# A change to a kernel

A Trainium2 kernel in raw Bass. Each change is traced through the code before it is run; then its result is given, and at the end why.

## The inputs

From the reference program:

~~~python
D_MODEL = 1024
BATCH = 1
SEQ = 256
DEPTH = 2
CHUNK = 64
N_MIXERS = 2
HEAD_SIZE = 64
N_HEADS = D_MODEL // HEAD_SIZE
D_FF = 4 * D_MODEL
CONV_WIDTH = 3
D_DECAY_LORA = 64
D_AAA_LORA = 64
D_MV_LORA = 32
D_GATE_LORA = 160
N_CONV_LAYERS = (DEPTH + 1) // 2
N_RWKV_LAYERS = DEPTH // 2
N_VRES = max(N_RWKV_LAYERS - 1, 0)
N_MOD = 6
NORM_EPS = 1e-6
GN_EPS = 64e-5
Q_BLOCK = 128
HEAD_DIM = 64
A_HEADS = D_MODEL // HEAD_DIM
A_KV_HEADS = 4
IDX_HEADS = 8
IDX_DIM = 64
TOPK_MAX = 256
B_HEADS = D_MODEL // HEAD_DIM
D_FF_2 = 4 * D_MODEL
ROPE_THETA = 10000.0
EPS = 1e-6
N_A = DEPTH // 2
N_B = DEPTH - N_A
A_Q = A_HEADS * HEAD_DIM
A_KV = A_KV_HEADS * HEAD_DIM
A_QI = IDX_HEADS * IDX_DIM
A_IN = A_Q + 2 * A_KV + A_QI + IDX_DIM + IDX_HEADS
A_SPLITS = [A_Q, A_Q + A_KV, A_Q + 2 * A_KV, A_Q + 2 * A_KV + A_QI, A_Q + 2 * A_KV + A_QI + IDX_DIM]
B_QK = B_HEADS * HEAD_DIM
B_KV_IN = 2 * B_QK + B_HEADS
_drawn_inputs = setup_inputs
def setup_inputs(seed=0):
    out = dict(first_inputs(seed))
    for name, value in second_inputs(seed + 1).items():
        if name != "x":
            out[name + "_2"] = value
    return out
def setup_inputs(seed=0):
    import zlib
    import numpy as np
    out = dict(_drawn_inputs(seed))
    spreads = {}
    factors = {'rw_w1': 6.603,
     'rw_w2': 5.769,
     'rw_a0': 2.797,
     'rw_a1': 3.127,
     'rw_a2': 2.884,
     'rw_ln_w': 2.964,
     'rw_ln_b': 4.306,
     'g_kv_2': 29.45,
     'g_attn_b_2': 28.976,
     'g_mlp_2': 4.816,
     'g_final_2': 30.468}
    for name, (base, spread) in spreads.items():
        noise = np.random.default_rng([zlib.crc32(name.encode()), seed]).standard_normal(out[name].shape)
        drawn = base * np.exp(spread * noise) if base else spread * noise
        out[name] = __import__('jax').numpy.asarray(drawn.astype(out[name].dtype))
    for name, factor in factors.items():
        out[name] = (out[name] * factor).astype(out[name].dtype)
    return out
~~~

## The kernel

This version passes the check below. Parts that the changes do not touch are left out, as marked.

~~~python
from contextlib import ExitStack
import concourse.bass as bass
import numpy as np
from concourse import mybir
ALU = mybir.AluOpType
ACT = mybir.ActivationFunctionType
F32 = mybir.dt.float32
F32R = mybir.dt.float32r
AX_X = mybir.AxisListType.X
P = 128
SEQ = 256
D = 1024
KT = D // P
QT = SEQ // P
FF = 4 * D
GROUPS = FF // D
# ... lines 17 to 21 left out
UC = 256
UPD = D // UC
# ... lines 24 to 26 left out
RD, RA, RG = 64, 64, 160
# ... lines 28 to 32 left out
VEC_ADA_B, VEC_NORM_G, VEC_CONV_W, VEC_MU = 0, 96, 128, 152
VEC_W0, VEC_A0, VEC_KK, VEC_KA, VEC_RK, VEC_LNW, VEC_LNB = 200, 208, 216, 224, 232, 240, 248
VEC_C, VEC_FINAL, VEC_GA, VEC_GKV, VEC_GB, VEC_GMLP, VEC_GFIN = 256, 264, 272, 280, 288, 296, 312
N_VEC = 320
# ... lines 37 to 41 left out
CONST_COLS, CONST_AT = {}, [0]
# ... lines 43 to 82 left out
def build(nc, A, out):
    with ExitStack() as ctx:
        sems = {}
        def sem(name):
            if name not in sems:
                sems[name] = ctx.enter_context(nc.semaphore(name))
            return sems[name]
# ... lines 90 to 95 left out
        def at(name, shape, off, dt=F32):
            return nc.alloc_sbuf_tensor_at(name, shape, dt, offset=off)
        def new(name, shape, dt=F32):
            return at(name, shape, here(4 * int(np.prod(shape[1:]))), dt)
        FM = [P, KT, SEQ]
        FMB = 4 * KT * SEQ
        NSTAGE = 4
# ... lines 103 to 106 left out
        act_off = [here(FMB) for _ in range(4)]
        h_hi, h_lo, z_hi, z_lo = (at(n, FM, o, F32R) for n, o in zip(("h_hi", "h_lo", "z_hi", "z_lo"), act_off))
        tmp_off = top[0]
        tmp = new("tmp", FM)
        sq = new("sq", FM)
        r_off = [here(FMB) for _ in range(6)]
        scr_off = here(26 * 1024)
        part_cols = [CONST_AT[i + 1] - CONST_AT[i] for i in range(3)]
        const_off = [here(4 * part_cols[0])]
        const_off += [here(4 * max(part_cols[1:]))] * 2
        const = [at(f"const{i}", [P, n], o) for i, (n, o) in enumerate(zip(part_cols, const_off))]
        vecT = new("vecT", [P, N_VEC])
        mods = [new(f"mod{i}", [P, 48]) for i in range(2)]
# ... lines 120 to 125 stand in the diff
            return const[i][:, lo - CONST_AT[i]:hi - CONST_AT[i]]
        ident, mean_w, ones_w, head_ones, head_mean, rot_w = (c_(n) for n in ("ident", "mean", "ones", "head_ones", "head_mean", "rot"))
        level_t = c_("level_t").rearrange("p (j q) -> p j q", j=6)
        admit, causal = c_("admit"), c_("causal")
        PACK = P + SEQ
        KEYS = (P, SEQ)
# ... lines 132 to 141 stand in the diff
        PADT = SEQ + 2
        u_pad = at("u_pad", [P, KT, PADT], scr_off)
# ... lines 144 to 146 left out
        RW = [at(f"rw{i}", FM, r_off[i]) for i in range(6)]
# ... lines 148 to 154 left out
        lora_in_w, lora_in_a, lora_in_g = rw_c, rw_a, rw_v
# ... lines 156 to 210 left out
        acc = [ctx.enter_context(nc.psum_tensor(f"acc{i}", [P, 2, SEQ], F32)) for i in range(4)]
        un = [ctx.enter_context(nc.psum_tensor(f"un{i}", [P, 2, SEQ], F32)) for i in range(2)]
        stat_ps = ctx.enter_context(nc.psum_tensor("stat_ps", [P, 2, SEQ], F32))
        misc = ctx.enter_context(nc.psum_tensor("misc", [P, 2, SEQ], F32))
# ... lines 215 to 230 left out
        def cols(w, c0, n=UC, r0=0):
            return [(0, n, w[r0:r0 + D, c0:c0 + n].rearrange("(t p) n -> p t n", p=P))]
# ... lines 233 to 249 left out
        U_CONV_IN = add_dense(A["conv_w_in"][0], 3 * D)
        U_CONV_OUT = add_dense(A["conv_w_out"][0], D)
        U_MLP = [add_mlp(A["mlp_w1"][0], A["mlp_w2"][0])]
# ... lines 253 to 277 left out
        NU = len(units)
# ... lines 279 to 294 left out
        N_CONV, N_MLP0, N_RW, N_MLP1, N_FIN1, N_A, N_MLP2, N_B, N_MLP3, N_OUT = range(10)
        N_MLP = [N_MLP0, N_MLP1, N_MLP2, N_MLP3]
        H_BASE = {N_CONV: 0, N_MLP0: 8, N_MLP1: 16, N_A: 24, N_MLP2: 32, N_B: 40, "B_q": 48, N_MLP3: 56}
        H_ODD_ON_POOL = [H_BASE[n] for n in (N_A, N_MLP2, N_B, N_MLP3)]
        ROPE_USE = (0, 1, 2, 3, 5, 6, 7, 8)
        ROPE_KI, ROPE_QI, ROPE_K, ROPE_Q, N_ROPE = 0, 1, 3, 4, 8
        const_in, const_b_in, x_loaded, vec_loaded, lora_loaded, bf_loaded = (sem(n) for n in ("const_in", "const_b_in", "x_loaded", "vec_loaded", "lora_loaded", "bf_loaded"))
        landed = [sem(f"unit_landed{i}") for i in range(NSTAGE)]
        hi_made, lo_made, unit_done, un_free = (sem(n) for n in ("hi_made", "lo_made", "unit_done", "un_free"))
# ... lines 304 to 319 stand in the diff
            wkv_prepare += [("t1", j, 0), ("t1", j, 1), ("dx", j, 0), ("dx", j, 1)]
        WKV_CHAIN_AFTER = (0, 1, 2, 4, 6, 8, 10, 12, 14, 16, 18, 20)
        wkv_chain = [(step, c, c // 2) for c in range(CHUNKS) for step in ("rhs", "u", "sy")]
        WKV_STEPS = []
        for n, step in enumerate(wkv_prepare):
# ... lines 325 to 332 left out
        def wkv_steps(p):
            for step, j, h in WKV_STEPS:
                chain_step = step in ("rhs", "u", "sy")
# ... lines 336 to 358 stand in the diff
                    sp.dma_start(lora1[:, :, RD:RD + RA], A["rw_a1"][0].rearrange("(t p) n -> p t n", p=P)).then_inc(lora_loaded, 16)
                    sp.dma_start(lora1[:, :, RD + RA:], A["rw_g1"][0].rearrange("(t p) n -> p t n", p=P)).then_inc(lora_loaded, 16)
                    sp.dma_start(lora_w2[0:RD, :], A["rw_w2"][0]).then_inc(lora_loaded, 16)
                    sp.dma_start(lora_w2[RD:RD + RA, :], A["rw_a2"][0]).then_inc(lora_loaded, 16)
                    sp.dma_start(lora_g2a[:, :], A["rw_g2"][0, 0:P, :]).then_inc(lora_loaded, 16)
                    sp.dma_start(lora_g2b[:, :], A["rw_g2"][0, P:RG, :]).then_inc(lora_loaded, 16)
                if u == U_MLP[1] + UPD:
                    sp.wait_ge(sem("x_ready"), 8 * N_MLP1 + 8)
                    sp.dma_start(const[2][:], A["const_table"][:, CONST_AT[2]:]).then_inc(const_b_in, 16)
# ... lines 368 to 379 stand in the diff
            sp.dma_start(out_v, out_tok[:]).then_inc(sem("stored"), 16)
            sp.wait_ge(sem("stored"), 16)
        tp_done, x_ready = sem("tp_done"), sem("x_ready")
        sq_ready, stat_done, log_done, ms_ready, root_ready = (sem(n) for n in ("sq_ready", "stat_done", "log_done", "ms_ready", "root_ready"))
# ... lines 384 to 400 left out
        f_abs, f_exp, f_one, f_log, f_ready, f_bcast, cumk_ready, cumq_ready = (
# ... lines 402 to 411 stand in the diff
            chain = sem("pool_chain")
            count = [0]
            def link(ins):
# ... lines 415 to 454 stand in the diff
            for m in (b_bd, k_bd, v_bd, ar[0], ar[1]):
                ins = G.memset(m[:], 0.0)
# ... lines 457 to 474 left out
            def build_ar(p):
# ... lines 476 to 485 left out
                G.tensor_tensor(m[:, :, P:P + CHUNK], in_chunks(rw_r, p, 0, P), wc, ALU.mult).then_inc(sem("built"), 1)
            def gate_products(p):
                spread = lambda vec: vecT[:, vec + p:vec + p + 1].to_broadcast([P, SEQ])
                link(G.tensor_tensor(rw_c[:, p, :], rw_r[:, p, :], rw_k[:, p, :], ALU.mult))
                G.tensor_tensor(rw_c[:, p, :], rw_c[:, p, :], spread(VEC_RK), ALU.mult).then_inc(rk_ready, 1)
                if p == 0:
                    pool.wait_ge(lora2_out, 20)
# ... lines 493 to 498 stand in the diff
                        pool.wait_ge(sem("inv_ready"), 12 * p + 2)
                    else:
                        pool.wait_ge(sem("t1_done"), 10 * p + 2 * (j - 2))
                    G.tensor_tensor(n_m[(j - 1) % 2][:], n_t[:], level_t[:, j, :].unsqueeze(1).to_broadcast([P, CHUNKS, P]), ALU.mult)\
# ... lines 503 to 509 left out
            for step, j in GROUP_POOL:
                if step == "weigh":
                    pool.wait_ge(yc_ready, j + 1)
                    t = slice(*GN_GROUPS[j])
                    G.tensor_tensor(rw_k[:, t, :], y_wkv[:, t, :], rw_k[:, t, :], ALU.mult).then_inc(weighed, 1)
                elif step == "gate":
                    pool.wait_ge(bonus_shifted, j + 1)
                    t = slice(2 * j, 2 * j + 2)
                    G.tensor_tensor(rw_v[:, t, :], rw_v[:, t, :], g_wkv[:, t, :], ALU.mult).then_inc(bonus_gated, 1)
                else:
# ... lines 520 to 522 left out
                    G.tensor_tensor(rw_k[:, t, :], rw_k[:, t, :], rw_v[:, t, :], ALU.add).then_inc(group_done, 1)
            def odd_lows(n):
                for k in range(1, KT, 2):
                    pool.wait_ge(h_hi_made, H_BASE[n] + k + 1)
                    G.tensor_tensor(h_lo[:, k, :], tmp[:, k, :], h_hi[:, k, :].bitcast(F32), ALU.subtract).then_inc(h_odd_made, 1)
# ... lines 528 to 551 left out
        def _(act):
            A_ = nc.scalar.activation
            def split_half(u, s):
# ... lines 555 to 562 left out
                A_(w_hi[u % 2][:, half, 0:n], stage[u % NSTAGE][:, half, 0:n], ACT.Copy).then_inc(hi_made, 1)
            def split(u):
                split_half(u, 0)
                split_half(u, 1)
            chain = sem("act_chain")
            count = [0]
            def link(ins):
                count[0] += 1
                ins.then_inc(chain, 1)
                act.wait_ge(chain, count[0])
# ... lines 573 to 592 left out
            def norm_root(n):
                act.wait_ge(stat_done, n + 1)
                A_(rstd[:, 1, :], stat_ps[:, 0, :], ACT.Ln, bias=eps_norm).then_inc(log_done, 1)
                act.wait_ge(log_done, n + 1)
                A_(rstd[:, 2, :], rstd[:, 1, :], ACT.Exp, scale=-0.5).then_inc(root_ready, 1)
            def norm_split(base, hi, shift):
                for t in range(KT):
                    act.wait_ge(normed, base + t + 1)
                    if shift is None:
                        A_(hi[:, t, :], tmp[:, t, :], ACT.Copy).then_inc(h_hi_made, 1)
                    else:
                        A_(hi[:, t, :], tmp[:, t, :], ACT.Identity, bias=shift[:, t:t + 1]).then_inc(h_hi_made, 1)
            def z_split(zc, j):
                act.wait_ge(zf_ready, zf_count(zc))
                A_(z_hi[:, 2 * j:2 * j + 2, :], zf[zc % 2][:], ACT.Copy).then_inc(z_hi_made, 1)
            def evac(u, v, dst, scale=1.0):
                act.wait_ge(unit_done, u + 1)
                A_(dst, un[v % 2][:], ACT.Copy, scale=scale).then_inc(un_free, 1)
            def mlp(m, n_next):
                u, v, zc = U_MLP[m], V_MLP[m], Z_MLP[m]
                for g in range(GROUPS):
                    for j in range(UPD):
# ... lines 615 to 617 left out
                        if j < UPD - 1:
                            split(uu + 2)
                            z_split(zc + UPD * g + j, j)
                        else:
# ... lines 622 to 639 stand in the diff
                    evac(U_CONV_IN + j, V_CONV + j, dst)
# ... lines 641 to 647 stand in the diff
            def mix_split(m):
                act.wait_ge(mix_ready, m + 1)
                A_(mix_dst[m // KT][:, m % KT, :], mixf[:, m % 4, :], ACT.Copy).then_inc(mix_hi, 1)
            for t in range(KT + 2):
                if t < KT:
                    act.wait_ge(hs_normed, t + 1)
                    A_(tmp[:, t, :], tmp[:, t, :], ACT.Identity, bias=mods[1][:, t:t + 1]).then_inc(hs_shifted, 1)
# ... lines 655 to 658 left out
            def wkv_build(p):
# ... lines 660 to 669 left out
                A_(v_bd[HD:P, :, CHUNK:P], v[HD:P], ACT.Copy).then_inc(v_built, 1)
            def lora1_outs(n):
# ... lines 672 to 674 left out
                if n == 0:
                    A_(lora_h[0:RD, 0, :], acc[0][0:RD, 0, :], ACT.Tanh).then_inc(lora1_out, 1)
                elif n == 1:
                    A_(lora_h[RD:RD + RA, 1, :], acc[1][RD:RD + RA, 0, :], ACT.Copy).then_inc(lora1_out, 1)
                else:
                    A_(lora_h[:, 2, :], acc[2][:, 0, :], ACT.Sigmoid).then_inc(lora1_out, 1)
                    A_(lora_h[0:RG - P, 3, :], acc[3][0:RG - P, 0, :], ACT.Sigmoid).then_inc(lora1_out, 1)
            def lora2_outs(which):
                dst, vec = ((rw_a, VEC_A0), (rw_c, VEC_W0))[which]
                for t in range(KT):
                    if t % 2 == 0:
                        act.wait_ge(lora2_done, 4 * which + t // 2 + 1)
                    A_(dst[:, t, :], acc[t // 2][:, t % 2, :], ACT.Sigmoid, bias=vecT[:, vec + t:vec + t + 1]).then_inc(lora2_out, 1)
            for j in range(12):
                dst = (rw_k, rw_r, rw_v)[j // 4]
# ... lines 690 to 863 left out
        def _(dve):
# ... lines 865 to 867 left out
            def link(ins):
                count[0] += 1
                ins.then_inc(chain, 1)
                dve.wait_ge(chain, count[0])
# ... lines 872 to 879 left out
            def split(u):
                split_half(u, 0)
                split_half(u, 1)
# ... lines 883 to 893 left out
            def norm_split(base, g, shift, hi, lo):
                for t in range(KT + 2):
                    if t < KT:
                        if base == H_BASE["B_q"] and t % 2:
                            dve.wait_ge(h_odd_made, KT // 2 * H_ODD_ON_POOL.index(H_BASE[N_B]) + t // 2 + 1)
                        norm_mul(tmp, t, g).then_inc(normed, 1)
                    if t >= 2 and base in H_ODD_ON_POOL:
                        if t % 2 == 0:
                            k = t - 2
                            dve.wait_ge(h_hi_made, base + k + 1)
                            V.tensor_tensor(lo[:, k, :], tmp[:, k, :], hi[:, k, :].bitcast(F32), ALU.subtract).then_inc(h_lo_made, 2)
                    elif t >= 2:
                        k = t - 2
                        dve.wait_ge(h_hi_made, base + k + 1)
                        if shift is None:
                            ins = V.tensor_tensor(lo[:, k, :], tmp[:, k, :], hi[:, k, :].bitcast(F32), ALU.subtract)
                        else:
                            ins = V.scalar_tensor_tensor(out=lo[:, k, :], in0=tmp[:, k, :], scalar=shift[:, k:k + 1],
                                                         in1=hi[:, k, :].bitcast(F32), op0=ALU.add, op1=ALU.subtract)
                        ins.then_inc(h_lo_made, 1)
# ... lines 914 to 933 left out
            def mlp(m, gate):
                u, v, zc = U_MLP[m], V_MLP[m], Z_MLP[m]
                for g in range(GROUPS):
                    for j in range(UPD):
                        uu = u + 2 * UPD * g + j
                        k = zc + UPD * g + j
                        dve.wait_ge(relu_ready, 4 * GROUPS * m + UPD * g + j + 1)
# ... lines 941 to 944 left out
                        if j < UPD - 1:
                            split(uu + 2)
                            z_split(k, j)
                        else:
# ... lines 949 to 961 stand in the diff
            V.tensor_copy(vecT[:], flat(un[0])[:, 0:N_VEC]).then_inc(un_free, 1)
# ... lines 963 to 965 left out
            dve.wait_ge(silu_e, 1)
# ... lines 967 to 1014 stand in the diff
                if j < 8:
                    split(U_CONV_IN + j + 2)
                else:
                    k = j - 8
                    t0 = 2 * k
                    dve.wait_ge(unit_done, U_CONV_IN + j + 1)
# ... lines 1021 to 1030 left out
                                                         op0=ALU.mult, op1=ALU.add)
                        link(ins)
# ... lines 1033 to 1050 stand in the diff
                c = VEC_MU + 8 * which + t
                return V.scalar_tensor_tensor(out=dst, in0=sq[:, t, :], scalar=vecT[:, c:c + 1], in1=tmp[:, t, :], op0=ALU.mult, op1=ALU.add)
            mix_dst = ((h_hi, h_lo), (z_hi, z_lo), (h_hi, h_lo))
# ... lines 1054 to 1058 left out
            def mix_low(m):
                hi, lo = mix_dst[m // KT]
                if m == KT:
# ... lines 1062 to 1068 stand in the diff
                if 1 <= t <= KT:
                    k = t - 1
# ... lines 1071 to 1075 left out
            def mixes(m0, m1):
                for m in range(m0, m1 + 2):
                    if m < m1:
# ... lines 1079 to 1085 stand in the diff
                if j == 4:
                    dve.wait_ge(unit_done, U_RWK + 4)
                    mixes(2 * KT, 3 * KT)
                split(U_RWK + j + 2)
# ... lines 1090 to 1096 left out
                if j == 6:
                    for k in range(4):
                        dve.wait_ge(ss_done, k + 1)
                        V.tensor_scalar(tmp[:, 2 * k:2 * k + 2, :], acc[k][:], 1e-24, None, ALU.max).then_inc(ss_ready, 1)
# ... lines 1101 to 1105 left out
                if j == 8:
                    link(V.scalar_tensor_tensor(out=tmp[:], in0=tmp[:], scalar=-3.0, in1=sq[:], op0=ALU.add, op1=ALU.mult))
# ... lines 1108 to 1113 stand in the diff
                    for t in range(KT):
                        ins = V.tensor_scalar(tmp[:, t, :], rw_a[:, t, :], -1.0, vecT[:, VEC_KA + t:VEC_KA + t + 1], ALU.add, ALU.mult)
# ... lines 1116 to 1138 left out
            for slot in range(PAIRS + 1):
                for n, (step, p, j, h) in enumerate(wkv_steps(slot)):
                    half, half2 = slice(2 * h, 2 * h + 2), slice(2 * P * h, 2 * P * (h + 1))
                    xt = inv_t[p % 2]
                    if step == "gram":
# ... lines 1144 to 1146 left out
                        V.tensor_tensor(n_t[:, half, :], raw_n, bc4(c_("before"), 2), ALU.mult)
                        V.tensor_tensor(n_m[0][:, half, :], raw_n, bc4(level_t[:, 1, :], 2), ALU.mult)
                        link(V.tensor_tensor(lrb_t[p % 2][:, half, :], acc[h][:, :, P:P + CHUNK], bc4(c_("upto"), 2), ALU.mult))
                        V.tensor_tensor(xt[:, half, :], xt[:, half, :], bc4(ident, 2), ALU.add).then_inc(inv_ready, 1)
                    elif step == "tok":
                        raw_k = acc[2 + h]
                        V.tensor_tensor(lak_t[p % 2][:, half, :], raw_k[:, :, 0:P], bc4(c_("before"), 2), ALU.mult)
# ... lines 1154 to 1161 left out
                    elif step == "sy":
                        c = j
                        last = w_end[:, p, c:c + 1]
                        if c < CHUNKS - 1:
# ... lines 1166 to 1170 left out
                            if c == 0:
                                V.tensor_scalar(state[0][:], stat_ps[:, 0, 0:P], last, None, ALU.mult).then_inc(state_ready, 1)
# ... lines 1173 to 1241 left out
            def scores(qt):
                dst = score[:, QUERY[qt]]
# ... lines 1244 to 1318 left out
            for t in range(KT):
                norm_mul(tmp, t, vecT[:, VEC_GFIN:VEC_GFIN + KT]).then_inc(normed, 1)
# ... lines 1321 to 1325 left out
        def _(pe):
            MM = nc.tensor.matmul
# ... lines 1328 to 1351 left out
            def sum_squares(n, t):
                pe.wait_ge(sq_ready, 8 * n + t + 1)
                if t == 0 and n:
                    pe.wait_ge(ms_ready, n)
                    pe.wait_ge(root_ready, n)
                ins = MM(stat_ps[:, 0, :], mean_w, sq[:, t, :], start=(t == 0), stop=(t == KT - 1))
                if t == KT - 1:
                    ins.then_inc(stat_done, 1)
            def norm_stats(n):
                for t in range(KT):
                    sum_squares(n, t)
            def keep_warm(v, n):
                free_bank(v)
                for _ in range(n):
                    MM(flat(un[v % 2]), ident, const[0][:, 0:2 * SEQ], start=True, stop=True)
# ... lines 1367 to 1372 stand in the diff
                sum_squares(n, KT - 2)
                sum_squares(n, KT - 1)
            def h_ready(base):
                def ready(kt):
                    if kt % 2 and base in H_ODD_ON_POOL:
                        pe.wait_ge(h_odd_made, KT // 2 * H_ODD_ON_POOL.index(base) + kt // 2 + 1)
                    else:
                        pe.wait_ge(h_lo_made, base + kt + 1)
# ... lines 1381 to 1401 stand in the diff
                ins = nc.tensor.transpose(flat0[:, P * i:P * i + n], vec_in[0:n, i, :], ident[0:n, 0:n])
            ins.then_inc(tp_done, 1)
            pe.wait_ge(x_loaded, 16)
            for j in range(4):
# ... lines 1406 to 1409 left out
                for m in range(2):
# ... lines 1411 to 1446 stand in the diff
                pe.wait_ge(lora_mixed, n + 1)
                c0 = (0, RD, RD + RA)[n]
                outs = ((acc[0][0:RD, 0, :], c0, RD),), ((acc[1][RD:RD + RA, 0, :], c0, RA),), ((acc[2][:, 0, :], c0, P), (acc[3][0:RG - P, 0, :], c0 + P, RG - P))
                for out_, c, m in outs[n]:
                    for t in range(KT):
                        ins = MM(out_, lora1[:, t, c:c + m], (lora_in_w, lora_in_a, lora_in_g)[n][:, t, :], start=(t == 0), stop=(t == KT - 1))
# ... lines 1453 to 1466 left out
            for j in range(12):
                free_bank(V_RKV + j)
                unit(U_RWK + j, un[(V_RKV + j) % 2], ((h_hi, h_lo), (z_hi, z_lo), (h_hi, h_lo))[j // 4],
# ... lines 1470 to 1472 left out
                if 7 <= j <= 8:
# ... lines 1474 to 1479 stand in the diff
                            ins = MM(acc[k][:, m, :], head_ones, tmp[:, 2 * k + m, :], start=True, stop=True)
# ... lines 1481 to 1591 left out
            def attention(kind, k_of, v_of):
                b = HEADS * kind
                for i in range(-3, HEADS + 1):
# ... lines 1595 to 1604 left out
                    if 0 <= i < HEADS:
# ... lines 1606 to 1609 left out
                        dst = flat((stat_ps, misc)[i % 2])
# ... lines 1611 to 1732 left out
~~~

## The check

Each version is built for the chip and then run in the instruction-level simulator with its race detector on. The run must end, and the outputs must be finite and agree with the reference within bounds. A version can fail by a data race, a semaphore race, a deadlock, NaN or inf, wrong values, a read of memory that it has not written, or a refusal by the build. The simulator fills memory that was never written with NaN and refuses most reads of bytes that still belong to an earlier tile.

## Change 1, to the kernel above

~~~diff
--- before.py
+++ after.py
@@ -120,6 +120,7 @@
         gain = new("gain", [P, 4, KT])
         small = new("small", [P, 64])
         rstd = new("rstd", [P, 3, SEQ])
+        c_rep = new("c_rep", [P, KT, 32])
         def c_(name):
             lo, hi = CONST_COLS[name]
             i = max(i for i in range(3) if CONST_AT[i] <= lo)
@@ -132,10 +133,9 @@
         QUERY = (slice(0, P), slice(P, PACK))
         x_in = at("x_in", [P, QT, D], scr_off)
         vec_in = at("vec_in", [P, 3, P], scr_off + 8192)
-        ada_acc = at("ada_acc", [P, 6 * D], r_off[0])
-        ada_first = [at(f"ada_first{i}", [P, KT, UC], o) for i, o in enumerate(act_off + [tmp_off] + r_off[3:6])]
-        ada_dve = ada_first[6]
-        ada_pool = [ada_first[5], ada_first[7]]
+        ada_off = act_off + [tmp_off] + r_off[0:5]
+        ada_buf = [at(f"ada_buf{i}", [P, 2, D], o) for i, o in enumerate(ada_off)]
+        ada_row = [at(f"ada_row{i}", [P, 2 * P], r_off[5] + 1024 * i) for i in range(2)]
         c_silu = small[:, 0:8]
         eps_norm, eps_group = small[:, 32:33], small[:, 33:34]
         b_gate = at("b_gate", FM, scr_off + 16 * 1024)
@@ -304,16 +304,28 @@
         VEC_DMAS = 2
         def freed(v):
             return v + 1 if v < V_X else v - 3
-        N_ADA = 6 * D // UC
+        ADA_SETS = 12
+        ADA_PIECES = 4
+        N_ADA = ADA_SETS * ADA_PIECES
         ADA_FIRST = 8
-        ADA_PE = (2, 7)
-        ADA_ORDER = (2, 0, 1, 3, 4, 7, 5, 6)
-        ADA_DVE = (1, 3, 5) + tuple(range(9, 20, 2)) + tuple(range(N_ADA + 2, 2 * N_ADA, 3))
-        ADA_POOL = tuple(a for a in range(2 * N_ADA) if a not in ADA_DVE + ADA_PE)
-        def ada_cols(a):
-            return cols(A["ada_w"][a // N_ADA], a % N_ADA * UC)[0][2]
-        def ada_count(units_of, a_end):
-            return sum(a < a_end for a in units_of)
+        ADA_ONCE, ADA_RING = 5, 5
+        def ada_slot(k):
+            return k if k < ADA_ONCE else ADA_ONCE + (k - ADA_ONCE) % ADA_RING
+        def ada_landing(k):
+            return (k - ADA_FIRST) // ADA_RING + 1
+        def ada_src(k):
+            s, q = k // ADA_PIECES, k % ADA_PIECES
+            w = A["ada_w"][s // 6]
+            return w[2 * P * q:2 * P * (q + 1), D * (s % 6):D * (s % 6 + 1)].rearrange("(t p) n -> p t n", p=P)
+        def ada_after(slot):
+            return ADA_FIRST + slot if ADA_FIRST + slot < N_ADA else None
+        def ada_set_copied_at(slot):
+            return slot // 4 + 2 if slot % 4 == 3 and slot // 4 + 2 < ADA_SETS else None
+        def ada_set_turned_at(slot):
+            return ada_set_copied_at(slot - 1) if slot else None
+        def ada_set_added_at(slot):
+            return ada_set_copied_at(slot - 2) if slot > 1 else None
+        S_CONV, S_OUT, S_MLP = 0, 12, 16
         WKV_LEVELS = range(1, 6)
         wkv_prepare = [("gram", 0, 0), ("gram", 0, 1), ("tok", 0, 0), ("tok", 0, 1), ("x1", 0, 0), ("x1", 0, 1)]
         for j in WKV_LEVELS:
@@ -336,23 +348,28 @@
                 if 0 <= p - chain_step < PAIRS:
                     yield step, p - chain_step, j, h
         block = ctx.enter_context(nc.Block())
+        ada_first_landed = [sem(f"ada_first_landed{i}") for i in range(ADA_FIRST)]
+        ada_landed = [sem(f"ada_landed{i}") for i in range(ADA_RING)]
+        ada_used, ada_copied, ada_turned, ada_added = (sem(n) for n in ("ada_used", "ada_copied", "ada_turned", "ada_added"))
+        const_mid_in = sem("const_mid_in")
         @block.sync
         def _(sp):
             sp.dma_start(vec_in[:, 0:2, :], A["vec_table"][0:2 * P].rearrange("(t r) q -> r t q", r=P)).then_inc(vec_loaded, 16)
             sp.dma_start(vec_in[0:N_VEC - 2 * P, 2, :], A["vec_table"][2 * P:]).then_inc(vec_loaded, 16)
-            for i in range(2):
-                sp.dma_start(const[i][:], A["const_table"][:, CONST_AT[i]:CONST_AT[i + 1]]).then_inc(const_in, 16)
+            sp.dma_start(const[0][:], A["const_table"][:, CONST_AT[0]:CONST_AT[1]]).then_inc(const_in, 16)
             sp.dma_start(x_in[:], A["x"][0].rearrange("(a p) d -> p a d", p=P)).then_inc(x_loaded, 16)
-            for a in range(ADA_FIRST):
-                sp.dma_start(ada_first[a][:], ada_cols(a)).then_inc(sem(f"ada_first_landed{a}"), 16)
-            ada_at = [U_CONV_IN + NSTAGE] + [U_CONV_IN + 2 * k + 8 for k in range(5)] + [U_MLP[0] + 1] +\
-                [U_MLP[0] + 8 * g + d + 7 for g in range(GROUPS) for d in (UPD, UPD + 2)][:-1]
             def load_unit(u):
                 if u >= NSTAGE:
                     sp.wait_ge(lo_made, 2 * (u - NSTAGE + 1))
                 for lo, hi, src in units[u]:
                     sp.dma_start(stage[u % NSTAGE][:, :, lo:hi], src).then_inc(landed[u % NSTAGE], 32 // len(units[u]))
-            for u in range(NU):
+            for k in range(ADA_FIRST):
+                if k == ADA_FIRST - 1:
+                    load_unit(0)
+                sp.dma_start(ada_buf[ada_slot(k)][:], ada_src(k)).then_inc(ada_first_landed[k], 16)
+            for u in range(1, NU):
+                if u == U_MLP[0] + 8:
+                    sp.dma_start(const[1][:], A["const_table"][:, CONST_AT[1]:CONST_AT[2]]).then_inc(sem("const_mid_in"), 16)
                 if u == U_RWK + NSTAGE:
                     sp.wait_ge(sem("x_ready"), 8 * N_RW + 8)
                     sp.dma_start(lora1[:, :, 0:RD], A["rw_w1"][0].rearrange("(t p) n -> p t n", p=P)).then_inc(lora_loaded, 16)
@@ -368,12 +385,6 @@
                 if u == U_F:
                     sp.wait_ge(sem("x_ready"), 8 * N_MLP2 + 8)
                     sp.dma_start(b_f[:], A["b_f_2"].rearrange("(h a) -> h a", a=1)).then_inc(bf_loaded, 16)
-                if u in ada_at:
-                    k = ada_at.index(u) + ada_count(ADA_DVE, ADA_FIRST)
-                    if u == ada_at[0]:
-                        sp.wait_ge(sem("ada_summed_pe"), 1)
-                    sp.wait_ge(sem("ada_dve_done"), k)
-                    sp.dma_start(ada_dve[:], ada_cols(ADA_DVE[k])).then_inc(sem("ada_dve_landed"), 16)
                 load_unit(u)
             out_v = out[0].rearrange("(a p) d -> p a d", p=P)
             sp.wait_ge(un_free, freed(V_OUT + 3))
@@ -402,10 +413,7 @@
             sem(n) for n in ("f_abs", "f_exp", "f_one", "f_log", "f_ready", "f_bcast", "cumk_ready", "cumq_ready"))
         qk_done, max_ready, exp_done, sum_ready, p0_ready, p1_ready, pt_done, pt_out, pv_done = (
             sem(n) for n in ("qk_done", "max_ready", "exp_done", "sum_ready", "p0_ready", "p1_ready", "pt_done", "pt_out", "pv_done"))
-        silu_e, silu_ready, ada_summed_pe = sem("silu_e"), sem("silu_ready"), sem("ada_summed_pe")
-        ada_first_landed = [sem(f"ada_first_landed{a}") for a in range(ADA_FIRST)]
-        ada_pool_landed = [sem(f"ada_pool_landed{i}") for i in range(2)]
-        ada_dve_landed, ada_dve_done, ada_pool_done, ada_summed = (sem(n) for n in ("ada_dve_landed", "ada_dve_done", "ada_pool_done", "ada_summed"))
+        silu_e, silu_ready, rep_ready = sem("silu_e"), sem("silu_ready"), sem("rep_ready")
         @block.gpsimd
         def _(pool):
             G = nc.gpsimd
@@ -415,40 +423,18 @@
                 count[0] += 1
                 ins.then_inc(chain, 1)
                 pool.wait_ge(chain, count[0])
-            n_first = ada_count(ADA_POOL, ADA_FIRST)
-            def load_ada(k):
-                pool.dma_start(ada_pool[k % 2][:], ada_cols(ADA_POOL[k])).then_inc(ada_pool_landed[k % 2], 16)
-            pool.wait_ge(sem("silu_ready"), 1)
-            for k, a in enumerate(ADA_POOL):
-                if k < n_first:
-                    pool.wait_ge(ada_first_landed[a], 16)
-                    w = ada_first[a]
-                else:
-                    if a >= N_ADA > ADA_POOL[k - 1]:
-                        pool.wait_ge(ada_summed, 4)
-                    pool.wait_ge(ada_pool_landed[k % 2], 16 * ((k - n_first) // 2 + 1))
-                    w = ada_pool[k % 2]
-                link(G.tensor_tensor(w[:], w[:], c_silu.unsqueeze(2).to_broadcast([P, KT, UC]), ALU.mult))
-                link(G.tensor_tensor(w[:, 0:4, :], w[:, 0:4, :], w[:, 4:8, :], ALU.add))
-                link(G.tensor_tensor(w[:, 0:2, :], w[:, 0:2, :], w[:, 2:4, :], ALU.add))
-                G.tensor_tensor(ada_acc[:, a % N_ADA * UC:(a % N_ADA + 1) * UC], w[:, 0, :], w[:, 1, :], ALU.add).then_inc(ada_pool_done, 1)
-                if k == n_first - 1:
-                    pool.wait_ge(ada_pool_done, n_first)
-                    pool.wait_ge(ada_dve_done, ada_count(ADA_DVE, ADA_FIRST))
-                    pool.wait_ge(ada_summed_pe, 1)
-                    load_ada(n_first)
-                    load_ada(n_first + 1)
-                elif n_first <= k and k + 2 < len(ADA_POOL):
-                    pool.wait_ge(ada_pool_done, k + 1)
-                    load_ada(k + 2)
+            for k in range(ADA_FIRST, N_ADA):
+                if k == ADA_FIRST:
+                    pool.wait_ge(ada_first_landed[k - 1], 16)
+                if k >= ADA_ONCE + ADA_RING:
+                    pool.wait_ge(ada_used, k - ADA_RING + 1)
+                pool.dma_start(ada_buf[ada_slot(k)][:], ada_src(k)).then_inc(ada_landed[ada_slot(k) - ADA_ONCE], 16)
             for m in range(KT):
                 pool.wait_ge(mix_hi, m + 1)
                 G.tensor_tensor(h_lo[:, m, :], mixf[:, m % 4, :], h_hi[:, m, :].bitcast(F32), ALU.subtract).then_inc(mix_lo, 1)
             pool.wait_ge(sem("xx_ready"), KT)
             for dst, which in ((lora_in_w, 1), (lora_in_a, 4), (lora_in_g, 5)):
                 mu = vecT[:, VEC_MU + 8 * which:VEC_MU + 8 * which + 8].unsqueeze(2).to_broadcast([P, KT, SEQ])
-                if dst is lora_in_g:
-                    pool.wait_ge(sem("ada_summed_pe"), 6)
                 link(G.tensor_tensor(dst[:], sq[:], mu, ALU.mult))
                 G.tensor_tensor(dst[:], dst[:], tmp[:], ALU.add).then_inc(sem("lora_mixed"), 1)
             pool.wait_ge(sem("lora2_done"), 8)
@@ -493,6 +479,7 @@
                 G.tensor_tensor(rw_k[:, p, :], g_wkv[:, p, :], spread(VEC_LNW), ALU.mult).then_inc(sem("gate_weighed"), 1)
             build_bk(0)
             build_ar(0)
+            pool.wait_ge(const_mid_in, 16)
             for p in range(PAIRS):
                 for j in WKV_LEVELS[1:]:
                     if j == 2:
@@ -622,18 +609,31 @@
                             split_half(uu + 2, 0)
                             z_split(zc + UPD * g + j, j)
                             split_half(uu + 2, 1)
+                            if m == 0:
+                                copy_set(ada_set_copied_at(S_MLP + 2 * UPD * g + j))
                     if g < GROUPS - 1:
                         for j in range(UPD):
                             split(u + 2 * UPD * g + UPD + j + 2)
+                        if m == 0:
+                            copy_set(ada_set_copied_at(S_MLP + 2 * UPD * g + 2 * UPD - 1))
                     else:
                         last_splits(u + 2 * UPD * g + UPD, n_next)
+            def copy_set(s):
+                if s is None:
+                    return
+                act.wait_ge(ada_used, ADA_PIECES * (s + 1))
+                if s >= 2:
+                    act.wait_ge(ada_turned, s - 1)
+                A_(ada_row[s % 2][:], misc[:, s % 2, :], ACT.Copy).then_inc(ada_copied, 1)
             load_tables(6)
             act.wait_ge(un_free, freed(V_VEC))
             A_(small[:, 8:16], vecT[:, VEC_C:VEC_C + KT], ACT.Exp, scale=-1.0).then_inc(silu_e, 1)
             norm_stats(N_CONV)
+            copy_set(0)
             split(0)
+            copy_set(1)
+            norm_split(H_BASE[N_CONV], h_hi, mods[0][:, 0:8])
             split(1)
-            norm_split(H_BASE[N_CONV], h_hi, mods[0][:, 0:8])
             for j in range(12):
                 if j < 8:
                     dst = (b_gate if j < 4 else tmp)[:, 2 * (j % 4):2 * (j % 4) + 2, :]
@@ -641,7 +641,9 @@
                 split(U_CONV_IN + j + 2)
                 if j >= 8:
                     z_split(Z_CONV + j - 8, j - 8)
+                copy_set(ada_set_copied_at(S_CONV + j))
             last_splits(U_CONV_OUT, N_MLP0)
+            copy_set(ada_set_copied_at(S_OUT + UPD - 1))
             norm_split(H_BASE[N_MLP0], h_hi, mods[0][:, 24:32])
             mlp(0, N_RW)
             mix_dst = (h_hi, z_hi, h_hi)
@@ -949,13 +951,15 @@
                             split_half(uu + 2, 0)
                             z_split(k, j)
                             split_half(uu + 2, 1)
+                        if m == 0:
+                            add_set(ada_set_added_at(S_MLP + 2 * UPD * g + j))
                     for j in range(UPD):
                         if g < GROUPS - 1:
                             split(u + 2 * UPD * g + UPD + j + 2)
                         else:
                             last_residuals(u + 2 * UPD * g + UPD, gate, j)
-                        if m == 0 and j in (0, 2):
-                            ada()
+                        if m == 0:
+                            add_set(ada_set_added_at(S_MLP + 2 * UPD * g + UPD + j))
             V.memset(eps_norm, NORM_EPS)
             V.memset(eps_group, GN_EPS)
             dve.wait_ge(tp_done, 1)
@@ -967,48 +971,32 @@
             link(V.tensor_scalar(small[:, 16:24], small[:, 8:16], 1.0, None, ALU.add))
             link(V.reciprocal(small[:, 24:32], small[:, 16:24]))
             V.tensor_tensor(c_silu, vecT[:, VEC_C:VEC_C + KT], small[:, 24:32], ALU.mult).then_inc(silu_ready, 1)
+            dve.wait_ge(silu_ready, 1)
+            V.tensor_copy(c_rep[:], c_silu.unsqueeze(2).to_broadcast([P, KT, 32])).then_inc(rep_ready, 1)
             for j in range(2, 4):
                 dve.wait_ge(tp_done, 2 + j)
                 V.tensor_copy(x[:, 2 * j:2 * j + 2, :], un[(V_X + j) % 2][:]).then_inc(x_ready, 2)
-            dve.wait_ge(silu_ready, 1)
-            ada_done = [0]
-            def ada():
-                k = ada_done[0]
-                ada_done[0] += 1
-                a = ADA_DVE[k]
-                if a < ADA_FIRST:
-                    dve.wait_ge(ada_first_landed[a], 16)
-                    w = ada_first[a]
-                else:
-                    dve.wait_ge(ada_dve_landed, 16 * (k + 1 - ada_count(ADA_DVE, ADA_FIRST)))
-                    w = ada_dve
-                    if a >= N_ADA > ADA_DVE[k - 1]:
-                        dve.wait_ge(ada_summed, 4)
-                dst = ada_acc[:, a % N_ADA * UC:(a % N_ADA + 1) * UC]
-                link(V.tensor_scalar(dst, w[:, 0, :], c_silu[:, 0:1], None, ALU.mult))
-                for t in range(1, KT):
-                    ins = V.scalar_tensor_tensor(out=dst, in0=w[:, t, :], scalar=c_silu[:, t:t + 1], in1=dst, op0=ALU.mult, op1=ALU.add)
-                    if t < KT - 1:
-                        link(ins)
-                ins.then_inc(ada_dve_done, 1)
-            def mod_out(layer, c0, c1, k):
-                dve.wait_ge(ada_summed_pe, k)
-                V.tensor_tensor(mods[layer][:, c0:c1], misc[:, 0, c0:c1], vecT[:, VEC_ADA_B + 48 * layer + c0:VEC_ADA_B + 48 * layer + c1],
-                                ALU.add).then_inc(ada_summed, 1)
-                dve.wait_ge(ada_summed, k)
+            def add_set(s):
+                if s is None:
+                    return
+                dve.wait_ge(ada_turned, s + 1)
+                by_block = lambda m: m.rearrange("p (j b) -> p j b", b=2)
+                turned = stat_ps[:, s % 2, :].rearrange("p (b j r) -> p j b r", b=2, r=32)[:, :, :, 0]
+                c0 = 8 * (s % 6)
+                V.tensor_tensor(by_block(mods[s // 6][:, c0:c0 + 8]), turned, by_block(vecT[:, VEC_ADA_B + 8 * s:VEC_ADA_B + 8 * s + 8]),
+                                ALU.add).then_inc(ada_added, 1)
+                dve.wait_ge(ada_added, s + 1)
             def mod_gain(layer, sub):
                 link(V.scalar_tensor_tensor(out=gain[:, 2 * layer + sub, :], in0=mods[layer][:, 24 * sub + 8:24 * sub + 16], scalar=1.0,
                                             in1=vecT[:, VEC_NORM_G + 8 * (2 * layer + sub):VEC_NORM_G + 8 * (2 * layer + sub) + 8],
                                             op0=ALU.add, op1=ALU.mult))
-            ada()
             norm_stats(N_CONV)
-            for _ in range(1, ada_count(ADA_DVE, ADA_FIRST)):
-                ada()
             split(0)
-            split(1)
-            mod_out(0, 0, 16, 1)
+            add_set(0)
+            add_set(1)
             mod_gain(0, 0)
             norm_split(H_BASE[N_CONV], gain[:, 0, :], mods[0][:, 0:8], h_hi, h_lo)
+            split(1)
             link(V.memset(u_pad[:, :, 0:2], 0.0))
             conv_w = [vecT[:, VEC_CONV_W + 8 * k:VEC_CONV_W + 8 * k + 8] for k in range(3)]
             for j in range(12):
@@ -1033,18 +1021,14 @@
                     V.tensor_tensor(zf[(Z_CONV + k) % 2][:], conv_y[:], b_gate[:, t0:t0 + 2, :], ALU.mult).then_inc(zf_ready, 1)
                     split(U_CONV_IN + j + 2)
                     z_split(Z_CONV + k, k)
-                if j % 2:
-                    ada()
-            mod_out(0, 16, 24, 2)
+                add_set(ada_set_added_at(S_CONV + j))
             for j in range(UPD):
                 last_residuals(U_CONV_OUT, mods[0][:, 16:24], j)
+                add_set(ada_set_added_at(S_OUT + j))
             norm_stats(N_MLP0)
-            mod_out(0, 24, 40, 3)
             mod_gain(0, 1)
             norm_split(H_BASE[N_MLP0], gain[:, 1, :], mods[0][:, 24:32], h_hi, h_lo)
-            mod_out(0, 40, 48, 4)
             mlp(0, mods[0][:, 40:48])
-            mod_out(1, 0, 24, 5)
             mod_gain(1, 0)
             norm_stats(N_RW)
             def mix(dst, t, which):
@@ -1062,7 +1046,6 @@
                     dve.wait_ge(mix_lo, KT)
                 dve.wait_ge(mix_hi, m + 1)
                 V.tensor_tensor(lo[:, m % KT, :], mixf[:, m % 4, :], hi[:, m % KT, :].bitcast(F32), ALU.subtract).then_inc(mix_lo, 1)
-            dve.wait_ge(ada_pool_done, len(ADA_POOL))
             for t in range(KT + 1):
                 if t < KT:
                     norm_mul(tmp, t, gain[:, 2, :]).then_inc(hs_normed, 1)
@@ -1079,7 +1062,6 @@
                         mix_in(m)
                     if m - 2 >= m0:
                         mix_low(m - 2)
-            mod_out(1, 24, 48, 6)
             mod_gain(1, 1)
             mixes(KT, 2 * KT)
             for j in range(12):
@@ -1108,6 +1090,7 @@
                     link(V.scalar_tensor_tensor(out=rw_kk[:], in0=rw_kk[:], scalar=0.5, in1=tmp[:], op0=ALU.mult, op1=ALU.mult))
                 if j == 9:
                     dve.wait_ge(lora2_out, 16)
+                    dve.wait_ge(const_mid_in, 16)
                     for t in range(KT):
                         ins = V.tensor_tensor_scan(rw_c[:, t, :], c_("resets"), rw_c[:, t, :], 0.0, ALU.mult, ALU.add)
                     ins.then_inc(cum_ready, 1)
@@ -1367,6 +1350,8 @@
             def last_units(u, n, ready, first=True):
                 for j in range(UPD):
                     unit(u + j, acc[j], (z_hi, z_lo), ready if j == 0 else None, first=first)
+                    if u == U_CONV_OUT:
+                        ada_piece(S_OUT + j)
                     if j:
                         sum_squares(n, 2 * j - 2)
                         sum_squares(n, 2 * j - 1)
@@ -1381,21 +1366,53 @@
                 return ready
             def z_ready(zc):
                 return lambda kt: pe.wait_ge(z_lo_made, zc + kt // 2 + 1) if kt % 2 == 0 else None
+            def ada_products(k):
+                s, q = k // ADA_PIECES, k % ADA_PIECES
+                if k < ADA_FIRST:
+                    pe.wait_ge(ada_first_landed[k], 16)
+                else:
+                    pe.wait_ge(ada_landed[ada_slot(k) - ADA_ONCE], 16 * ada_landing(k))
+                if k == 0:
+                    pe.wait_ge(rep_ready, 1)
+                if q == 0 and s >= 2:
+                    pe.wait_ge(ada_copied, s - 1)
+                for t in range(2):
+                    for j in range(4):
+                        ins = MM(misc[32 * j:32 * j + 32, s % 2, :], c_rep[:, 2 * q + t, :], ada_buf[ada_slot(k)][:, t, 2 * P * j:2 * P * (j + 1)],
+                                 start=(q == 0 and t == 0), stop=(q == ADA_PIECES - 1 and t == 1), skip_group_check=True)
+                ins.then_inc(ada_used, 1)
+            def turn_set(s):
+                pe.wait_ge(ada_copied, s + 1)
+                if s == 0:
+                    pe.wait_ge(ms_ready, 1)
+                    pe.wait_ge(root_ready, 1)
+                if s >= 2:
+                    pe.wait_ge(ada_added, s - 1)
+                for b in range(2):
+                    ins = nc.tensor.transpose(stat_ps[:, s % 2, P * b:P * b + P], ada_row[s % 2][:, P * b:P * b + P], ident)
+                ins.then_inc(ada_turned, 1)
+            def ada_piece(slot):
+                if ada_after(slot) is not None:
+                    ada_products(ada_after(slot))
+                if ada_set_turned_at(slot) is not None:
+                    turn_set(ada_set_turned_at(slot))
             def mlp(m, n, n_next):
                 u, v, zc = U_MLP[m], V_MLP[m], Z_MLP[m]
                 for g in range(GROUPS):
                     for j in range(UPD):
                         free_bank(v + UPD * g + j)
                         unit(u + 2 * UPD * g + j, un[(v + j) % 2], (h_hi, h_lo), h_ready(H_BASE[n]) if g == 0 and j == 0 else None)
+                        if m == 0:
+                            ada_piece(S_MLP + 2 * UPD * g + j)
                     if g == GROUPS - 1:
-                        if m == 0:
-                            ada_sum(0, 24, 5)
                         last_units(u + 2 * UPD * g + UPD, n_next, z_ready(zc + UPD * g), first=False)
                         continue
                     for j in range(UPD):
                         unit(u + 2 * UPD * g + UPD + j, acc[j], (z_hi, z_lo), z_ready(zc + UPD * g) if j == 0 else None,
                              first=(g == 0), last=False)
-            pe.wait_ge(const_in, 32)
+                        if m == 0:
+                            ada_piece(S_MLP + 2 * UPD * g + UPD + j)
+            pe.wait_ge(const_in, 16)
             pe.wait_ge(vec_loaded, 16 * VEC_DMAS)
             flat0 = flat(un[0])
             for i, n in enumerate((P, P, N_VEC - 2 * P)):
@@ -1411,36 +1428,17 @@
                     for a in range(QT):
                         ins = nc.tensor.transpose(un[(V_X + j) % 2][:, m, P * a:P * a + P], x_in[:, a, P * (2 * j + m):P * (2 * j + m) + P], ident)
                 ins.then_inc(tp_done, 1)
-            def ada_sum(c0, c1, k):
-                if k > 1:
-                    pe.wait_ge(ada_summed, k - 1)
-                per = UC // P
-                for c in (range(c0, c1) if k > 1 else [per * a + m for a in ADA_ORDER for m in range(per)]):
-                    a = (N_ADA if k >= 5 else 0) + c * P // UC
-                    if a in ADA_PE:
-                        pe.wait_ge(silu_ready, 1)
-                        pe.wait_ge(ada_first_landed[a], 16)
-                        for t in range(KT):
-                            ins = MM(misc[:, 0, c:c + 1], ada_first[a][:, t, c * P % UC:c * P % UC + P], c_silu[:, t:t + 1],
-                                     start=(t == 0), stop=(t == KT - 1))
-                        continue
-                    if c * P % UC == 0:
-                        a_end = a + 1
-                        pe.wait_ge(ada_dve_done, ada_count(ADA_DVE, a_end))
-                        pe.wait_ge(ada_pool_done, ada_count(ADA_POOL, a_end))
-                    ins = MM(misc[:, 0, c:c + 1], ada_acc[:, P * c:P * c + P], ones_w[:, 0:1], start=True, stop=True)
-                ins.then_inc(ada_summed_pe, 1)
             norm_stats(N_CONV)
-            ada_sum(0, 16, 1)
+            for k in range(ADA_FIRST):
+                ada_products(k)
+            turn_set(0)
+            turn_set(1)
             for j in range(12):
                 free_bank(V_CONV + j)
                 unit(U_CONV_IN + j, un[(V_CONV + j) % 2], (h_hi, h_lo), h_ready(H_BASE[N_CONV]) if j == 0 else None)
-            ada_sum(16, 24, 2)
+                ada_piece(S_CONV + j)
             last_units(U_CONV_OUT, N_MLP0, z_ready(Z_CONV))
-            ada_sum(24, 40, 3)
-            ada_sum(40, 48, 4)
             mlp(0, N_MLP0, N_RW)
-            ada_sum(24, 48, 6)
             def lora1_products(n):
                 if n == 0:
                     pe.wait_ge(lora_loaded, 16 * 7)
@@ -1474,6 +1472,7 @@
                     lora2_products(j - 7)
                 if j == 6:
                     pe.wait_ge(lora1_out, 4)
+                    pe.wait_ge(const_mid_in, 16)
                     for k in range(4):
                         pe.wait_ge(kksq_ready, k + 1)
                         for m in range(2):
~~~

### Trace

1. Hunks in order.
 - c_rep [P,8,32] is added (1 KiB per partition).
 - ada_acc and ada_first become ten 8 KiB ada_buf slots over h_hi, h_lo, z_hi, z_lo, tmp and r_off[0:5]. Two ada_row tiles lie in r_off[5].
 - Slot arithmetic and schedule functions are added: 12 sets of 4 pieces.
 - New semaphores are added.
 - SP loads const[0], pieces 0-7 and unit 0, and later const[1] on const_mid_in.
 - Pool loses its products, issues pieces 8-47, and gains a const_mid_in wait.
 - ACT gains copy_set, which moves misc to ada_row. Its split(1) moves after norm_split.
 - DVE loses ada/mod_out. It gains c_rep, add_set (stat_ps to mods) and a const_mid_in wait.
 - PE gains ada_products (misc), turn_set (stat_ps), ada_piece and a const_mid_in wait.

2. Ring. `ada_slot(k)` gives 0-4 for k = 0-4 and 5 + (k-5)%5 after that. k=8 goes to slot 8, k=10 to slot 5, k=13 to slot 8, k=47 to slot 7. `ada_landing` gives 1 for k=8, 1 for k=12, 2 for k=13 and 8 for k=47, the last counting 12, 17, ..., 47. Pool waits `ada_used, k - ADA_RING + 1`: for k=10 that is 6, so piece 5 in slot 5 has been read. For k=47 it is 43, piece 42 in slot 7. Each landing semaphore has one DMA in flight, since reuse waits on the product that waited for the previous landing. The ring is sound.

3. Does norm_split write tmp or h_hi while pieces 0-4 lie there? DVE runs add_set(0) and add_set(1) first, and the second waits `ada_turned` 2. PE issues turn_set(1) after all eight products, and the Trainium skill's TensorE page says MATMULs complete in program order. ACT's h_hi writes wait `normed`. Ordered.

4. Set arithmetic. Each piece covers 256 contraction rows and 1024 columns. The output `misc[32 * j:32 * j + 32, s % 2, :]` has 256 columns in quadrant j, all 32 rows alike. The start flag at q=0, t=0 clears bits of the whole bank in that quadrant, but the other half's set is already complete, so no sum is lost. After the transpose, stat_ps column 128b+32j holds output column 256j+128b+n on partition n. by_block's "(j b)" matches that. The operands are legal: DVE has one PSUM input, and the output starts at 0/32/64/96.

5. Constants. const[1] and const[2] share an offset, and const[2] loads much later. PE waits const_mid_in before head_ones, DVE before "resets", Pool before level_t. Which names lie in const[0] is in lines left out. The `const_in` wait falls from 32 to 16, matching one DMA.

6. Slot schedule. Piece 8+slot follows unit slot, so set 2 is finished at slot 3, copied at slot 3, turned at 4 and added at 5. Sets 3, 4, 5 are turned at 8, 12, 16 and added at 9, 13, 17. Set 11 is turned at 40 and added at 41. copy_set waits `ada_used` 4(s+1) and, for s≥2, `ada_turned` s-1, protecting ada_row[s%2]. Nothing there is circular.

7. Is misc safe between PE and ACT? PE issues products 0-7 in one loop, and set 1 has no wait on copy_set(0), because `if q == 0 and s >= 2` skips it. ACT's copy_set(0) starts at ada_used 4 and reads misc[:, 0, :] while products 4-7 may write misc[:, 1, :]. misc is [P,2,256] fp32 = 2 KiB, one bank, and the read covers all quadrants. Bytes are disjoint, but the skill's PSUM page makes a TensorE write against a ScalarE read in one bank and quadrant a collision, disjoint columns included. This is unordered, and it repeats later since set s waits only for copy s-2. turn_set(1) against add_set(0) in stat_ps has the same form.

8. Does stat_ps also carry an overlap of bytes? It is shared with `MM(stat_ps[:, 0, :], mean_w, sq[:, t, :], start=(t == 0), ...)`. For N_CONV, turn_set(0) waits ms_ready 1 and root_ready 1, so that side closes. For N_MLP0, PE runs in last_units(U_CONV_OUT): unit 0, ada_piece(12), unit 1, ada_piece(13), sum_squares(1, 0).
 - ada_piece(12) turns set 4 into stat_ps[:, 0, :].
 - DVE's add_set(4) runs at slot 13, after last_residuals j=1, and reads stat_ps[:, 0, ...].
 - sum_squares(1, 0) waits sq_ready 9, ms_ready 1 and root_ready 1. The last two were met before the convolution.

9. Could sq_ready 9 imply that add_set(4) is done? Square tile 0 needs x tile 0, from last_residuals j=0, which precedes add_set(4) on DVE. The body of last_residuals and the squares' producer are left out, but last_residuals j=2 consumes acc[2], which PE has not computed before sum_squares(1, 0), so the signal cannot be expected from there. ada_piece(13) issues piece 21 (set 5, q=1): its only wait is a landing. No wait on ada_added 5 stands before the overwrite; the next such wait is turn_set(6) at slot 20. The start matmul of N_MLP0 can thus overwrite set 4 while or before DVE reads it.

10. Does a transpose also break the running sum? Turns fall at slots 12 and 16. Slot 12 precedes sum_squares(1, 0), and slot 16 follows unit U_MLP[0], which waited for the normalised h. The accumulation itself stays whole. At the end, set 11 is turned at slot 40, before the last group's sums.

11. Ranking. The misc bank overlap of step 7 comes first, during the opening sets. The stat_ps byte overlap of steps 8 and 9 follows at the convolution output and needs no bank rule. Both are unordered accesses. Finite wrong modulation values would be possible on some schedules, but the missing order exists on every schedule. A data race is the forecast.

Verdict before the run: it fails with a data race (chance of passing: 9 in 100).

### Result

The version failed with a data race.

~~~text
PsumBankConflict: PSUM bank conflict (core 0): PE WRITE(misc) and the earlier Activation READ(misc) both use PSUM bank 7, partitions 0-31, and nothing orders them: the earlier instruction is Activation instruction #12 and engine PE is only synchronized with Activation instructions through #9.
Prior Instruction I-1103 : ACT Activation wait:S[ada_used]>=4 out=[dt.float32@ada_row0_86_set:[[256, 128], [1, 256]]] in=[dt.float32@misc_set:[[512, 128], [1, 256]], 0, 1, 0] func=ActivationFunctionType.Copy  update:S[ada_copied]++1
Current Instruction I-6531 :  PE Matmult wait:S[ada_first_landed4]>=16 out=[dt.float32@misc_set+256:[[512, 32], [1, 256]]] in=[dt.float32@ada_buf4_80_set:[[2048, 128], [1, 256]], dt.float32@c_rep_73_set:[[256, 128], [1, 32]]] start_tensor_calc=True stop_tensor_calc=False tile_size=(128, 32) tile_position=(0, 0) 
~~~

## Trying a fix

Step 7 found this: copy_set(0), I-1103, reads misc after ada_used 4 while PE's piece 4, I-6531, writes the other half of bank 7. Each set must wait for the preceding copy. Its stat_ps twin and the overwrite of steps 8 and 9 need waits too.

~~~diff
--- before.py
+++ after.py
@@ -1353,4 +1353,6 @@
                     if u == U_CONV_OUT:
                         ada_piece(S_OUT + j)
+                        if j == 1:
+                            pe.wait_ge(ada_added, 5)
                     if j:
                         sum_squares(n, 2 * j - 2)
@@ -1375,6 +1377,6 @@
                 if k == 0:
                     pe.wait_ge(rep_ready, 1)
-                if q == 0 and s >= 2:
-                    pe.wait_ge(ada_copied, s - 1)
+                if q == 0 and s:
+                    pe.wait_ge(ada_copied, s)
                 for t in range(2):
                     for j in range(4):
@@ -1387,6 +1389,6 @@
                     pe.wait_ge(ms_ready, 1)
                     pe.wait_ge(root_ready, 1)
-                if s >= 2:
-                    pe.wait_ge(ada_added, s - 1)
+                if s:
+                    pe.wait_ge(ada_added, s)
                 for b in range(2):
                     ins = nc.tensor.transpose(stat_ps[:, s % 2, P * b:P * b + P], ada_row[s % 2][:, P * b:P * b + P], ident)
~~~

Copies and adds now finish before PE writes their bank again. From set 3 on, the copy wait is one that turn_set already makes in the same slot, and each add lies three slots before the next turn, so no cycle is visible. The wait for five adds relies on last_residuals at j=1 needing only units already issued, which is likely but rests on left-out lines. Constants moved out of const[0] are the other risk. Chance of passing: 77 in 100.

The patched version passed the check.

The run confirms that the patched version passes; it was not run on a chip. The waits order the accesses and cure the fault, giving up the overlap of a copy or add with the next set's writes. The first hunk, the wait for five adds, whose safety rested on left-out lines, was not tested alone. "Constants moved out of const[0]" is wrong: the change only loads `const[1]` later. The printed code shows no further place to mend.

## Why change 1 failed

The deciding rule is on the Trainium skill's PSUM page: two engines may not access one bank and quadrant at once, even at disjoint columns. Before the change, `ada_sum` waited `ada_summed, k - 1`, so PE returned to `misc` only after the DVE read.

A chip could be harmed, wherever the two accesses overlap in time. The page measured a TensorE write against a ScalarE read raising PSUM_COLLISION, completing with status 1004, with colliding readers mostly getting wrong data.

The trace in hindsight. The forecast was right, and step 7 decided it. One phrase there is too wide: "set s waits only for copy s-2". Set 2 is already ordered, because `turn_set(1)` waits `ada_copied` 2 ahead of it on PE. The later repeat begins at set 3, where `ada_piece` issues the products before the turn.

The failing run stopped at misc and so tested neither `stat_ps` hazard. Step 9 rests on left-out bodies of `last_residuals` and of the squares. The patched version orders the `turn_set(1)` pair with `ada_added, s` and the possible overwrite with `pe.wait_ge(ada_added, 5)`; its pass shows that these waits do not deadlock, not that each was needed.

To carry over. When a change lets PE write some columns of a PSUM tile while ScalarE or VectorE reads others, work out whether the two share a bank and a quadrant. If they do, look for a wait that orders them. Check the first sets apart, since a guard such as `s >= 2` can leave them without one.
